# A change to a kernel

A Trainium2 kernel in raw Bass. Each change is traced through the code before it is run; then its result is given, and at the end why.

## The inputs

From the reference program:

~~~python
D_MODEL = 2048
BATCH = 1
SEQ = 256
DEPTH = 1
CHUNK = 64
Q_BLOCK = 128
MEM_LEN = 256
EPS = 1e-6
CONV_WIDTH = 1024
SHORT_CONV_K = 3
DIFF_HEADS = 8
DIFF_QK_DIM = 64
DIFF_V_DIM = 2 * DIFF_QK_DIM
DIFF_QK_WIDTH = DIFF_HEADS * 2 * DIFF_QK_DIM
DIFF_WIDTH = DIFF_HEADS * DIFF_V_DIM
CROSS_HEADS = 4
CROSS_HEAD_DIM = 256
CROSS_WIDTH = CROSS_HEADS * CROSS_HEAD_DIM
N_BRANCH = 3
D_FF = 5632
FFN_CONV_K = 3
IN_SPLITS = (CONV_WIDTH, CONV_WIDTH, CONV_WIDTH, DIFF_QK_WIDTH, DIFF_QK_WIDTH, DIFF_WIDTH, CROSS_WIDTH)
IN_WIDTH = sum(IN_SPLITS)
IN_OFFSETS = tuple(int(o) for o in np.cumsum(IN_SPLITS)[:-1])
kernel_name = "hybrid_gated_conv_diffattn_memxattn_block"
_drawn_inputs = setup_inputs
def setup_inputs(seed: int = 0) -> dict:
    key = jax.random.key(seed)
    ks = jax.random.split(key, 26)
    def nrm(k, shape, scale):
        return jax.random.normal(k, shape, jnp.float32) * scale
    def gain(k, shape):
        return 1.0 + 0.05 * jax.random.normal(k, shape, jnp.float32)
    L, D = DEPTH, D_MODEL
    return {
        "x": nrm(ks[0], (BATCH, SEQ, D), 1.0),
        "mem": nrm(ks[1], (BATCH, MEM_LEN, D), 1.0),
        "g_mix_pre": gain(ks[2], (L, D)),
        "w_in": nrm(ks[3], (L, D, IN_WIDTH), D ** -0.5),
        "w_gate": nrm(ks[4], (L, D, N_BRANCH * D), D ** -0.5),
        "b_gate": nrm(ks[5], (L, N_BRANCH * D), 0.02),
        "conv_w": nrm(ks[6], (L, SHORT_CONV_K, CONV_WIDTH), SHORT_CONV_K ** -0.5),
        "w_conv_out": nrm(ks[7], (L, CONV_WIDTH, D), CONV_WIDTH ** -0.5),
        "lambda_q1": nrm(ks[8], (L, DIFF_QK_DIM), 0.1),
        "lambda_k1": nrm(ks[9], (L, DIFF_QK_DIM), 0.1),
        "lambda_q2": nrm(ks[10], (L, DIFF_QK_DIM), 0.1),
        "lambda_k2": nrm(ks[11], (L, DIFF_QK_DIM), 0.1),
        "g_diff_sub": gain(ks[12], (L, DIFF_V_DIM)),
        "w_diff_out": nrm(ks[13], (L, DIFF_WIDTH, D), DIFF_WIDTH ** -0.5),
        "g_mem": gain(ks[14], (L, D)),
        "w_mem_kv": nrm(ks[15], (L, D, 2 * CROSS_WIDTH), D ** -0.5),
        "w_cross_out": nrm(ks[16], (L, CROSS_WIDTH, D), CROSS_WIDTH ** -0.5),
        "w_o": nrm(ks[17], (L, D, D), D ** -0.5),
        "g_mix_post": gain(ks[18], (L, D)),
        "g_ffn_pre": gain(ks[19], (L, D)),
        "w_up": nrm(ks[20], (L, D, 2 * D_FF), D ** -0.5),
        "ffn_conv_w": nrm(ks[21], (L, FFN_CONV_K, 2 * D_FF), FFN_CONV_K ** -0.5),
        "w_down": nrm(ks[22], (L, D_FF, D), D_FF ** -0.5),
        "g_ffn_post": gain(ks[23], (L, D)),
    }
def setup_inputs(seed=0):
    import zlib
    import numpy as np
    out = dict(_drawn_inputs(seed))
    spreads = {}
    factors = {'b_gate': 8.0, 'lambda_k1': 8.0, 'lambda_q2': 8.0, 'g_mem': 8.0}
    for name, (base, spread) in spreads.items():
        noise = np.random.default_rng([zlib.crc32(name.encode()), seed]).standard_normal(out[name].shape)
        drawn = base * np.exp(spread * noise) if base else spread * noise
        out[name] = __import__('jax').numpy.asarray(drawn.astype(out[name].dtype))
    for name, factor in factors.items():
        out[name] = (out[name] * factor).astype(out[name].dtype)
    return out
~~~

## The kernel

This version passes the check below. Parts that the changes do not touch are left out, as marked.

~~~python
from contextlib import ExitStack
import concourse.bass as bass
from concourse import mybir
F32 = mybir.dt.float32
F32R = mybir.dt.float32r
ALU = mybir.AluOpType
ACT = mybir.ActivationFunctionType
AX = mybir.AxisListType
P = 128
NT = 2
TOK = NT * P
CW = 512
BPC = CW // P
KB = 2
RING = 4
EPS = 1e-6
LAMBDA_INIT = 0.8 - 0.6 * 1.0
AHEAD = 1
MID = [(0, 0), (0, 1), (0, 2), (0, 3), (1, 0), (1, 1), (1, 2), (1, 3)]
SQ = 32
WARM = 6
def build_block_kernel(nc, x, mem, g_mix_pre, w_in, w_gate, b_gate, conv_w, w_conv_out,
                       lambda_q1, lambda_k1, lambda_q2, lambda_k2, g_diff_sub, w_diff_out,
                       g_mem, w_mem_kv, w_cross_out, w_o, g_mix_post,
                       g_ffn_pre, w_up, ffn_conv_w, w_down, g_ffn_post, out):
    D = x.shape[2]
    CONV = conv_w.shape[2]
    FF = w_down.shape[1]
    CROSS = w_cross_out.shape[1]
    DIFF = w_diff_out.shape[1]
    DH, DQK = 8, 64
    CH, CHD = 4, CROSS // 4
    DK = D // P
    HK = CONV // P
    FK = FF // P
    NCH = D // CW
    NUP = FF // CW
    GATE_OF = (0, 2, 1)
    assert x.shape[1] == TOK and mem.shape[1] == TOK and DIFF == DH * P and CONV == DIFF == CROSS
    in_cols = {"cb": 0, "cc": CONV, "cv": 2 * CONV, "dq": 3 * CONV, "dk": 4 * CONV, "dv": 5 * CONV, "xq": 6 * CONV}
    proj = [("mv", 0), ("mv", 1), ("mk", 0), ("mk", 1), ("xq", 0), ("xq", 1),
            ("cc", 0), ("cv", 0), ("cc", 1), ("cv", 1), ("cb", 0), ("cb", 1),
            ("dq", 0), ("dq", 1), ("dk", 0), ("dk", 1), ("dv", 0), ("dv", 1)]
    NP = len(proj)
    turned = [p for p in proj if p[0] in ("mk", "xq", "cv", "cb", "dq", "dk")]
    TI = {p: k for k, p in enumerate(turned)}
    X_COPY = [8, 13, 18, 23]
    X_LOAD = [8, 11, 14, 17]
    CROSS_STEP = 7
    T_MERGE = len(turned)
    CONVS = [p for p in turned if p[0] in ("cv", "cb")]
    R_MERGE = len(CONVS)
    MOVED = 16 * (P // SQ) ** 2
    CB = DK // KB
    OB = HK // KB
    DB = FK // KB
    DBV = -(-DB // RING) * RING
    SB = CB + OB
    N_BR = NP * CB
    N_O = N_BR + 3 * NCH * SB
    N_UP = N_O + NCH * CB
    N_DN = N_UP + 2 * NUP * CB
    E_BR = NP // 2
    E_O = E_BR + 3 * NCH
    E_UP = E_O + NCH // 2
    E_DN = E_UP + NUP
    with ExitStack() as ctx:
        def sem(name):
            return ctx.enter_context(nc.semaphore(name))
        K = 1024
        base = -(-nc.sbuf_base // 32) * 32
        CONST, CONST_SIZE = 48 * K, 3 * K + 512
        RA = CONST + CONST_SIZE
        RB = RA + 32 * K
        RD = RB + 32 * K
        RC = RD + 76 * K
# ... lines 77 to 83 stand in the diff
        def const(name, shape):
            n = 4
            for d in shape[1:]:
                n *= d
            o = cpos[0]
            cpos[0] += -(-n // 32) * 32
            assert cpos[0] <= CONST + CONST_SIZE
            return at(name, o, shape)
        ident = const("ident", [P, P])
        NV = 2 * DK + 3 * HK + 1
        gmem_v = const("gmem_v", [P, DK])
        vecs = const("vecs", [P, NV])
        up_taps = const("up_taps", [P, 3, 2 * FK])
        g_sub = const("g_sub", [P, 1])
        minus_half = const("minus_half", [P, NT])
        lam_dots = const("lam_dots", [P, 2])
        lam_exp = const("lam_exp", [P, 2])
        minus_lam = const("minus_lam", [P, 1])
        sq_mem = const("sq_mem", [P, NT])
        sq_x = const("sq_x", [P, NT])
        mean_sq = const("mean_sq", [P, NT])
        r_mem = const("r_mem", [P, NT])
        r_x = const("r_x", [P, NT])
        r_mix = const("r_mix", [P, NT])
        r_h2 = const("r_h2", [P, NT])
        r_out = const("r_out", [P, NT])
        sq_part = const("sq_part", [P, NT, NCH])
        sq_mix = const("sq_mix", [P, NT])
        sq_h2 = const("sq_h2", [P, NT])
        sq_part2 = const("sq_part2", [P, NT, NCH])
        sq_down = const("sq_down", [P, NT])
        top = const("top", [P, NT, 2])
        neg_top = const("neg_top", [P, NT, 2])
        psum_e = const("psum_e", [P, NT, 2])
        inv_e = const("inv_e", [P, NT, 2])
        lam_inv = const("lam_inv", [P, NT])
        sq_o = const("sq_o", [P, NT])
        ms_o = const("ms_o", [P, NT])
        r_o = const("r_o", [P, NT])
        table_warm = const("table_warm", [P, NT])
        g_pre_v, g_ffn_v = vecs[:, 0:DK], vecs[:, DK:2 * DK]
        taps_v = vecs[:, 2 * DK:2 * DK + 3 * HK]
        hT_hi = at("hT_hi", RA, [P, DK, TOK], F32R)
        hT_lo = at("hT_lo", RA + 16 * K, [P, DK, TOK], F32R)
        h2_hi, h2_lo = hT_hi, hT_lo
        y_down = at("y_down", RA, [P, NT, D])
        g_last = at("g_last", RA + 16 * K, [P, D])
        memT_hi = at("memT_hi", RB, [P, DK, TOK], F32R)
        memT_lo = at("memT_lo", RB + 16 * K, [P, DK, TOK], F32R)
        qT = at("qT", RB, [P, HK, TOK])
        kT = at("kT", RB + 8 * K, [P, HK, TOK])
        v_tok = at("v_tok", RB + 16 * K, [P, NT, DIFF])
        xqT = at("xqT", RB + 24 * K, [P, HK, TOK])
        mixT_hi = at("mixT_hi", RB, [P, DK, TOK], F32R)
        mixT_lo = at("mixT_lo", RB + 16 * K, [P, DK, TOK], F32R)
        mem_sb = at("mem_sb", RC, [P, NT, D])
        y_conv_hi = at("y_conv_hi", RC, [P, HK, TOK], F32R)
        y_conv_lo = at("y_conv_lo", RC + 8 * K, [P, HK, TOK], F32R)
        x_res = at("x_res", RC, [P, NT, D])
        x_sb = at("x_sb", RD, [P, NT, D])
# ... lines 144 to 188 left out
        kept_hi = [at(f"kept_hi{s}", RD + 16 * K + 4 * K * s, [P, KB, CW], F32R) for s in range(RING)] + w_hi
        kept_lo = [at(f"kept_lo{s}", RD + 44 * K + 4 * K * s, [P, KB, CW], F32R) for s in range(RING)] + w_lo
# ... lines 191 to 202 left out
        MID_T = [PS[:, 4 + p % 4, :].rearrange("p (b t) -> p b t", t=P) for p in range(len(MID))]
        TURN = PS[:, 4:6, :].rearrange("p b (c t) -> p (b c) t", t=TOK)
        SCORE = PS[:, 6:8, :]
        SCORE_T = PS[:, 6:8, :].rearrange("p b (c t) -> p (b c) t", t=TOK)
        mem_in = [sem(f"mem_in{g}") for g in range(NCH)]
        mem_first = sem("mem_first")
        x_in = [sem(f"x_in{g}") for g in range(NCH)]
        gmem_in, vec_in, lam_in, up_rows_in = (sem(n) for n in ("gmem_in", "vec_in", "lam_in", "up_rows_in"))
        bias_in, xres_in, gpost_in, glast_in = (sem(n) for n in ("bias_in", "xres_in", "gpost_in", "glast_in"))
        raw_in = [sem(f"raw_in{s}") for s in range(RING)]
        stream_pace = sem("stream_pace")
        norm_pace, act_pace = sem("norm_pace"), sem("act_pace")
        hi_ready = sem("hi_ready")
        lo_ready = sem("lo_ready")
        block_done = sem("block_done")
        evacuated = [sem("evacuated0"), sem("evacuated1")]
        ident_ready, zero_ready, const_turned, const_ready = (sem(n) for n in ("ident_ready", "zero_ready", "const_turned", "const_ready"))
        first_turned = sem("first_turned")
        first_hi = sem("first_hi")
        prep_turned, prep_hi, prep_lo = (sem(n) for n in ("prep_turned", "prep_hi", "prep_lo"))
        squares = sem("squares")
        rms_ready = sem("rms_ready")
        rms_mean = sem("rms_mean")
        lam_mul, lam_dot, lam_e, lam_ready = (sem(n) for n in ("lam_mul", "lam_dot", "lam_e", "lam_ready"))
        turned_done = sem("turned_done")
        turned_read = sem("turned_read")
        proj_in = sem("proj_in")
        merge_in = sem("merge_in")
        x_copied = sem("x_copied")
        x_moved_in = [sem("x_moved_in0"), sem("x_moved_in1")]
        tap0, tap1 = sem("tap0"), sem("tap1")
        yconv_hi, yconv_lo = sem("yconv_hi"), sem("yconv_lo")
        x_scores, x_top, x_exp, x_norm, x_inv = (sem(n) for n in ("x_scores", "x_top", "x_exp", "x_norm", "x_inv"))
        x_pT, x_pT_in, x_oT, x_hi, x_lo, x_max = (sem(n) for n in ("x_pT", "x_pT_in", "x_oT", "x_hi", "x_lo", "x_max"))
        d_qk, d_scores, d_mask, d_max, d_top, d_exp = (sem(n) for n in ("d_qk", "d_scores", "d_mask", "d_max", "d_top", "d_exp"))
        d_inv, d_scaled, d_a, d_a_in, d_aT, d_o = (sem(n) for n in ("d_inv", "d_scaled", "d_a", "d_a_in", "d_aT", "d_o"))
        d_o_in = sem("d_o_in")
        d_sq, d_ms, d_r, d_on, d_oT, d_hi, d_lo = (sem(n) for n in ("d_sq", "d_ms", "d_r", "d_on", "d_oT", "d_hi", "d_lo"))
        gate_ready, gated_sum, mix_hi = (sem(n) for n in ("gate_ready", "gated_sum", "mix_hi"))
        first_tile, mix_last = sem("first_tile"), sem("mix_last")
        mid_turned, mid_hi, mid_lo = (sem(n) for n in ("mid_turned", "mid_hi", "mid_lo"))
        up_out, up_turned, up_conv = (sem(n) for n in ("up_out", "up_squares", "up_conv"))
        up_in = [sem("up_in_gate"), sem("up_in_value")]
        mix_sq, mix_sum, x_new, h2_sq = (sem(n) for n in ("mix_sq", "mix_sum", "x_new", "h2_sq"))
        silu_done, prod_done, act_hi_done, act_lo_done = (sem(n) for n in ("silu_done", "prod_done", "act_hi_done", "act_lo_done"))
        down_first = sem("down_first")
        down_sq, down_y, down_sum, out_ready, out_stored = (sem(n) for n in ("down_sq", "down_y", "down_sum", "out_ready", "out_stored"))
        block = ctx.enter_context(nc.Block())
        def cols(w, k0, c0):
            return w[0, k0 * P:(k0 + KB) * P, bass.ds(c0, CW)].rearrange("(c p) n -> p c n", p=P)
        mix_order = ([(0, i) for i in range(CB - KB)] + [(1, i) for i in range(CB - KB)]
                     + [(c, i) for c in range(2) for i in range(CB - KB, CB)])
        def mix_block(c, i):
            return mix_order[CB * c + i] if c < 2 else (c, i)
        def gate_slot(j):
            return gate_conv[:, bass.ds(BPC * j, BPC), :]
        def value_slot(j):
            return value_conv[:, bass.ds(BPC * j, BPC), :]
        def gate_block(j, b):
            return gate_conv[:, bass.ds(BPC * j + b, 1), :].rearrange("p a t -> p (a t)")
# ... lines 263 to 270 stand in the diff
                if not isinstance(n, int) or n + i >= RING:
                    sp.wait_ge(lo_ready, n + i - RING + 1)
                    if not isinstance(n, int):
                        sp.sem_inc(stream_pace, 1)
                sp.dma_start(raw[i % RING][:], cols(w, k0, c0)).then_inc(raw_in[i % RING], 16)
            def mem_columns(c0, c1, landed):
                sp.dma_start(mem_sb[:, :, c0:c1], mem[0, :, c0:c1].rearrange("(t p) n -> p t n", p=P)).then_inc(landed, 16)
            def constants():
                for dst, src in ((vec_rows[0:DK, :], g_mix_pre[0].rearrange("(b p) -> b p", p=P)),
                                 (vec_rows[DK:2 * DK, :], g_ffn_pre[0].rearrange("(b p) -> b p", p=P)),
                                 (vec_rows[2 * DK:2 * DK + 3 * HK, :], conv_w[0].rearrange("k (b p) -> (k b) p", p=P)),
                                 (vec_rows[2 * DK + 3 * HK:NV, :], g_diff_sub)):
                    sp.dma_start(dst, src).then_inc(vec_in, 16)
                sp.dma_start(up_rows[0:2 * FK, :, :], ffn_conv_w[0].rearrange("k (b p) -> b k p", p=P)).then_inc(up_rows_in, 16)
                for n, l in enumerate((lambda_q1, lambda_k1, lambda_q2, lambda_k2)):
                    sp.dma_start(lam_rows[:, n, :], l[0].partition_broadcast(P)).then_inc(lam_in, 16)
            def move_cross(h, a):
                if a == 2:
                    sp.wait_ge(x_norm, h + 1)
                    if h:
                        sp.wait_ge(x_pT, h)
                for m in range(P // SQ):
                    sp.dma_start(p_moved[SQ * m:SQ * (m + 1), a, :, :].rearrange("p q n -> p (q n)"),
                                 p_stage[SQ * a:SQ * (a + 1), m, :, :].rearrange("p q n -> p (q n)")).then_inc(x_pT_in, 16)
            def move_squares_proj(c, a):
                k = TI[proj[c]]
                if a == 0:
                    sp.wait_ge(evacuated[c % 2], c // 2 + 1)
                    if k:
                        sp.wait_ge(turned_done, k)
                    else:
                        sp.wait_ge(x_copied, NCH)
                        sp.wait_ge(squares, 4)
                for m in range(P // SQ):
                    sp.dma_start(proj_moved[SQ * m:SQ * (m + 1), a, :, :].rearrange("p q n -> p (q n)"),
                                 proj_stage[SQ * a:SQ * (a + 1), m, :, :, :].rearrange("p b t n -> p (b t n)")).then_inc(proj_in, 16)
            def move_diff(q, a):
                if a == 2:
                    sp.wait_ge(d_a, q + 1)
                    if not isinstance(q, int):
                        sp.sem_inc(stream_pace, 1)
                    if not (isinstance(q, int) and q == 0):
                        sp.wait_ge(d_aT, q)
                        if not isinstance(q, int):
                            sp.sem_inc(stream_pace, 1)
                for m in range(P // SQ):
                    sp.dma_start(a_moved[SQ * m:SQ * (m + 1), a, :, :].rearrange("p q n -> p (q n)"),
                                 a_stage[SQ * a:SQ * (a + 1), m, :, :].rearrange("p q n -> p (q n)")).then_inc(d_a_in, 16)
            def move_heads(half, a):
                if a == 0:
                    sp.wait_ge(d_on, NCH * (half + 1))
                for m in range(P // SQ):
                    sp.dma_start(o_moved[SQ * m:SQ * (m + 1), a, :, :].rearrange("p q n -> p (q n)"),
                                 o_stage[SQ * a:SQ * (a + 1), m, :, :, :].rearrange("p h t n -> p (h t n)")).then_inc(d_o_in, 16)
            for c, (name, half) in enumerate(proj):
                for i in range(CB):
                    if c == 0 and i == 0:
                        mem_columns(0, KB * P, mem_first)
                    if name == "mk":
                        load(c * CB, i, w_mem_kv, i * KB, half * CW)
                    elif name == "mv":
                        load(c * CB, i, w_mem_kv, i * KB, CROSS + half * CW)
                    else:
                        load(c * CB, i, w_in, i * KB, in_cols[name] + half * CW)
# ... lines 335 to 348 left out
            def moves(r, j, q, i):
                if isinstance(j, int):
# ... lines 351 to 354 left out
            def move_merged(j, a):
                if a == 0:
                    sp.wait_ge(gated_sum, NCH + j + 1)
                    if not isinstance(j, int):
                        sp.sem_inc(stream_pace, 1)
                    sp.wait_ge(turned_done, T_MERGE + j)
                    if not isinstance(j, int):
                        sp.sem_inc(stream_pace, 1)
                for m in range(P // SQ):
                    sp.dma_start(merge_moved[SQ * m:SQ * (m + 1), a, :, :].rearrange("p q n -> p (q n)"),
                                 merge_stage[SQ * a:SQ * (a + 1), m, :, :, :].rearrange("p b t n -> p (b t n)")).then_inc(merge_in, 16)
            def branch_step(r, j):
                q = NCH * r + j
                n = N_BR + SB * q
                for i in range(CB):
                    load(n, i, w_gate, i * KB, GATE_OF[r] * D + j * CW)
                    moves(r, j, q, i)
                    if r == 1 and isinstance(j, int) and j == 0 and i in (5, 7):
                        t = (5, 7).index(i)
                        sp.wait_ge(block_done, N_BR + SB * NCH)
                        sp.dma_start(x_res[:, t, :], x[0, t * P:(t + 1) * P, :]).then_inc(xres_in, 16)
                    if i == 4:
                        sp.wait_ge(evacuated[0], E_BR + q)
                        if not isinstance(q, int):
                            sp.sem_inc(stream_pace, 1)
                        sp.dma_start(bias_bc[:], b_gate[0, bass.ds(GATE_OF[r] * D + j * CW, CW)].partition_broadcast(P)).then_inc(bias_in, 16)
                for i in range(OB):
                    load(n, CB + i, (w_conv_out, w_cross_out, w_diff_out)[r], i * KB, j * CW)
                    if r == 2 and not isinstance(j, int):
                        move_merged(j - 1, i)
                    moves(r, j, q, CB + i)
            for r in range(3):
                branch_step(r, 0)
                if r == 2:
                    sp.wait_ge(block_done, N_BR + SB * 2 * NCH)
                    sp.dma_start(g_post[:], g_mix_post[0, :].partition_broadcast(P)).then_inc(gpost_in, 16)
                if r == 1:
                    branch_step(r, 1)
                with sp.Fori(1 + (r == 1), NCH) as j:
                    branch_step(r, j)
            for j in range(NCH):
                for i in range(CB):
                    c, kb = mix_block(j, i)
                    load(N_O + j * CB, i, w_o, kb * KB, c * CW)
                    if 0 <= CB * j + i - 7 < P // SQ:
                        move_merged(NCH - 1, CB * j + i - 7)
            def move_squares(j, half, a):
                if a == 0:
                    sp.wait_ge(up_out, 2 * j + half + 1)
                    if not isinstance(j, int):
                        sp.sem_inc(stream_pace, 1)
                    if not (isinstance(j, int) and j == 0):
                        sp.wait_ge(up_turned, 2 * j + half - 1)
                        if not isinstance(j, int):
                            sp.sem_inc(stream_pace, 1)
                for m in range(P // SQ):
                    sp.dma_start(up_moved[half][SQ * m:SQ * (m + 1), a, :, :].rearrange("p q n -> p (q n)"),
                                 up_stage[half][SQ * a:SQ * (a + 1), m, :, :, :].rearrange("p b t n -> p (b t n)")).then_inc(up_in[half], 16)
            def up_step(j, jp):
                for half in range(2):
                    for i in range(CB):
                        load(N_UP + 2 * CB * j, half * CB + i, w_up, i * KB, half * FF + j * CW)
                        if jp is not None and i < P // SQ:
                            move_squares(jp, half, i)
            up_step(0, None)
# ... lines 420 to 428 stand in the diff
                        elif CB <= i < CB + P // SQ:
                            move_squares(NUP - 1, 1, i - CB)
                    if i == 6 and isinstance(j, int):
                        sp.wait_ge(block_done, N_DN)
                        sp.dma_start(g_last[:], g_ffn_post[0, :].partition_broadcast(P)).then_inc(glast_in, 16)
            down_chunk(0)
            with sp.Fori(1, NCH) as j:
                down_chunk(j)
            for t in range(NT):
                for g in range(NCH):
                    sp.wait_ge(out_ready, NCH * t + g + 1)
                    sp.dma_start(out[0, t * P:(t + 1) * P, g * CW:(g + 1) * CW],
                                 y_down[:, t, g * CW:(g + 1) * CW]).then_inc(out_stored, 16)
            sp.wait_ge(out_stored, 16 * NT * NCH)
        @block.gpsimd
        def _(pool):
            nc.gpsimd.memset(ident[:], 0.0).then_inc(zero_ready, 1)
            nc.gpsimd.memset(minus_half[:], -0.5).then_inc(zero_ready, 1)
            pool.wait_ge(zero_ready, 2)
            nc.gpsimd.affine_select(out=ident[:], in_=ident[:], compare_op=ALU.not_equal, fill=1.0, base=0,
                                    pattern=[[-1, P]], channel_multiplier=1).then_inc(ident_ready, 1)
            rms_count = [0]
            def rms(dst, sums, width, n=NT):
                nc.gpsimd.tensor_scalar(mean_sq[:, 0:n], sums, 1.0 / width, EPS, ALU.mult, ALU.add).then_inc(rms_mean, 1)
                rms_count[0] += 1
                pool.wait_ge(rms_mean, rms_count[0])
                nc.gpsimd.tensor_tensor(dst, mean_sq[:, 0:n], minus_half[:, 0:n], ALU.pow).then_inc(rms_ready, 1)
                pool.wait_ge(rms_ready, rms_count[0])
            pool.wait_ge(squares, 2)
            rms(r_mem[:], sq_mem[:], D)
            def move_x(g):
                pool.wait_ge(x_copied, g + 1)
                if g >= 2:
                    pool.wait_ge(prep_turned, NCH + g - 1)
                for a in range(P // SQ):
                    for m in range(P // SQ):
                        pool.dma_start(x_moved[g % 2][SQ * m:SQ * (m + 1), a, :, :].rearrange("p q n -> p (q n)"),
                                       x_stage[g % 2][SQ * a:SQ * (a + 1), m, :, :, :].rearrange("p b t n -> p (b t n)")).then_inc(x_moved_in[g % 2], 16)
            for g in range(NCH):
                move_x(g)
            pool.wait_ge(squares, 4)
            rms(r_x[:], sq_x[:], D)
            def head_rows(h):
                if not (isinstance(h, int) and h == 0):
                    pool.wait_ge(d_scores, h)
                nc.gpsimd.tensor_copy(qk_head[:, 0, :], qT[:, bass.ds(h, 1), :])
                nc.gpsimd.tensor_copy(qk_head[:, 1, :], kT[:, bass.ds(h, 1), :]).then_inc(d_qk, 1)
            def head_norm(h):
                pool.wait_ge(d_sq, h + 1)
                pool.sem_inc(norm_pace, 1)
                nc.gpsimd.tensor_scalar(ms_o[:], sq_o[:], 1.0 / P, EPS, ALU.mult, ALU.add).then_inc(d_ms, 1)
                pool.wait_ge(d_ms, h + 1)
                nc.gpsimd.tensor_tensor(r_o[:], ms_o[:], minus_half[:], ALU.pow).then_inc(d_r, 1)
                pool.wait_ge(d_r, h + 1)
            pool.wait_ge(turned_done, T_MERGE)
            pool.wait_ge(x_lo, CH)
            head_rows(0)
            with pool.Fori(1, DH) as h:
                head_rows(h)
                head_norm(h - 1)
            head_norm(DH - 1)
            for t in range(NT):
                pool.wait_ge(mix_sum, t + 1)
                rms(r_mix[:, t:t + 1], sq_mix[:, t:t + 1], D, 1)
            pool.wait_ge(h2_sq, 1)
            rms(r_h2[:], sq_h2[:], D)
            for t in range(NT):
                pool.wait_ge(down_sum, t + 1)
                rms(r_out[:, t:t + 1], sq_down[:, t:t + 1], D, 1)
        @block.scalar
        def _(act):
            act.dma_start(gmem_rows[0:DK, :], g_mem[0].rearrange("(b p) -> b p", p=P)).then_inc(gmem_in, 16)
            act.sem_inc(down_sq, AHEAD)
            act.sem_inc(hi_ready, 1)
# ... lines 503 to 509 stand in the diff
            def prepare(G, g, src, gains, dst, blocks=range(BPC)):
                if blocks[0] == 0 and G == 0:
                    act.wait_ge(first_turned, 1)
                else:
                    act.wait_ge(prep_turned, G + 1)
                for b in blocks:
                    last = nc.scalar.activation(dst[:, BPC * g + b, :], src[:, b, :], ACT.Copy,
                                                scale=gains[:, BPC * g + b:BPC * g + b + 1])
                    if b % KB == KB - 1:
                        last.then_inc(prep_hi, 1)
            def row_squares(n, src, dst, t):
                if n:
                    act.wait_ge(squares, n)
                nc.scalar.activation(junk_wide[:], src[:, t, :], ACT.Square, accum_out=dst[:, t:t + 1]).then_inc(squares, 1)
            def evacuate(c, n_end, dst, scale):
                act.wait_ge(block_done, n_end)
                for t in range(NT):
                    last = nc.scalar.activation(dst[:, t, :], ACC[c % 2][:, t, :], ACT.Copy, scale=scale[:, t:t + 1])
                last.then_inc(evacuated[c % 2], 1)
            def after_projection(c):
                name, half = proj[c]
                s = slice(half * CW, (half + 1) * CW)
                n_end = (c + 1) * CB
                if c == 0:
                    act.wait_ge(rms_ready, 1)
                if c == 4:
                    act.wait_ge(rms_ready, 2)
                if name == "mv":
                    evacuate(c, n_end, mv_tok[:, :, s], r_mem)
                elif name == "dv":
                    evacuate(c, n_end, v_tok[:, :, s], r_x)
                elif name == "cc":
                    if half:
                        act.wait_ge(evacuated[(c - 1) % 2], (c - 1) // 2 + 1)
                    evacuate(c, n_end, cc_sb, r_x)
                elif name != "cv":
                    if TI[proj[c]]:
                        act.wait_ge(proj_in, MOVED * TI[proj[c]])
                    scale = r_mem if name == "mk" else r_x
                    act.wait_ge(block_done, n_end)
                    for t in range(NT):
                        last = nc.scalar.activation(proj_stage[:, :, :, t, :], ACC[c % 2][:, t, :].rearrange("p (b m n) -> p m b n", b=BPC, n=SQ),
                                                    ACT.Copy, scale=scale[:, t:t + 1])
                    last.then_inc(evacuated[c % 2], 1)
            def first_tap(k, dst, taps):
                act.wait_ge(turned_done, k + 1)
                for b in range(BPC):
                    last = nc.scalar.activation(dst[:, b, :], proj_ch[:, b, :], ACT.Copy, scale=taps[b])
                last.then_inc(tap0, 1)
            def cross_exp(h):
                act.wait_ge(x_top, h + 1)
                for t in range(NT):
                    last = nc.scalar.activation(p_cross[:, t, :], PS[:, 6, t * TOK:(t + 1) * TOK], ACT.Exp,
                                                bias=neg_top[:, 0, t:t + 1], scale=CHD ** -0.5,
                                                accum_out=psum_e[:, 0, t:t + 1])
                last.then_inc(x_exp, 1)
            def move_cross(h, a):
                for m in range(P // SQ):
                    act.dma_start(p_moved[SQ * m:SQ * (m + 1), a, :, :].rearrange("p q n -> p (q n)"),
# ... lines 569 to 632 left out
            def merge_hi(j, src):
                act.wait_ge(turned_done, T_MERGE + j + 1)
                nc.scalar.activation(mixT_hi[:, bass.ds(BPC * j, BPC), :], src, ACT.Copy, scale=0.5).then_inc(mix_hi, 1)
            def branch_step(r, j, jp):
                q = NCH * r + j
                n = N_BR + SB * q
                for i in range(SB):
                    split(n, i)
                    if i == 3 and isinstance(q, int) and q == 0:
                        after_projection(NP - 1)
                    if i == 10 and r == 2 and jp is not None:
                        merge_hi(jp, merge_turned[:])
                    first = isinstance(j, int) and j == 0
                    if i == 0 and not (first and r == 0) and (first or r < 2):
# ... lines 647 to 651 left out
                    if isinstance(j, int) and (r, j, i) in ((1, 1, 9), (2, 0, 8)):
# ... lines 653 to 655 left out
                    if r < 2 and i in (7, 8):
                        if i == 7:
                            act.wait_ge(d_a, q + 1)
                            if not isinstance(q, int):
                                act.sem_inc(act_pace, 1)
                            if not (isinstance(q, int) and q == 0):
                                act.wait_ge(d_aT, q)
                                if not isinstance(q, int):
                                    act.sem_inc(act_pace, 1)
# ... lines 665 to 694 left out
            def split_kept(n, i, fresh=False):
                act.wait_ge(raw_in[i % RING], 4 * n + 16 * (i // RING + 1))
                if not (fresh and i < RING):
                    act.wait_ge(block_done, n + i - 2 * RING + 1)
                nc.scalar.activation(kept_hi[i][:], raw[i % RING][:], ACT.Copy).then_inc(hi_ready, 1)
# ... lines 700 to 748 left out
            def up_evacuate(j, half):
                act.wait_ge(block_done, N_UP + CB * (2 * j + half + 1))
                if isinstance(j, int) and j == 0:
# ... lines 752 to 758 left out
            def up_first_tap(j, half, dst):
                act.wait_ge(up_turned, 2 * j + half + 1)
                if not isinstance(j, int):
                    act.sem_inc(act_pace, 1)
                for b in range(BPC):
                    last = nc.scalar.activation(dst(j, b), turned_ch[:, b, :], ACT.Copy,
                                                scale=up_taps[:, 2, bass.ds(half * FK + BPC * j + b, 1)])
                last.then_inc(tap0, 1)
            def gate_done(j, i):
# ... lines 768 to 771 left out
                if i == 6:
                    act.wait_ge(up_conv, 2 * j + 1)
                    if not isinstance(j, int):
                        act.sem_inc(act_pace, 1)
                    nc.scalar.activation(gate_slot(j), gate_slot(j), ACT.Silu).then_inc(silu_done, 1)
            def value_done(j, i):
                if i == 3:
                    up_first_tap(j, 1, value_block)
                if i == 7:
                    act.wait_ge(prod_done, AHEAD + j + 1)
                    if not isinstance(j, int):
                        act.sem_inc(act_pace, 1)
                    nc.scalar.activation(act_hi[:, bass.ds(BPC * j, BPC), :], value_slot(j), ACT.Copy).then_inc(act_hi_done, 1)
            def up_step(j, jp):
                n = N_UP + 2 * CB * j
                if jp is None:
# ... lines 788 to 792 left out
                for i in range(CB):
                    split(n, CB + i)
                    if jp is not None:
# ... lines 796 to 801 left out
            def down_squares(jp):
                act.wait_ge(block_done, N_DN + DBV * (jp + 1))
                for t in range(NT):
                    act.wait_ge(down_sq, AHEAD + NT * jp + t)
                    nc.scalar.activation(down_junk[:], PS[:, bass.ds(NT * jp + t, 1), :].rearrange("p a n -> p (a n)"), ACT.Square,
                                         accum_out=sq_part2[:, t, bass.ds(jp, 1)]).then_inc(down_sq, 1)
            def down_chunk(j, jp):
                for i in range(DB):
                    split(N_DN + DBV * j, i, down_landed(j, i), 1 if i < DB - 1 else 1 + DBV - DB)
                    if jp is None:
# ... lines 812 to 819 left out
            for t in range(NT):
                if t == 0:
                    act.wait_ge(down_first, 1)
                else:
                    act.wait_ge(block_done, N_DN + DBV * NCH)
# ... lines 825 to 828 left out
        def _(dve):
            def split(n, i, inc=1):
                dve.wait_ge(hi_ready, n + i + 1)
                nc.vector.tensor_tensor(w_lo[i % RING][:], raw[i % RING][:], w_hi[i % RING][:].bitcast(F32),
                                        ALU.subtract).then_inc(lo_ready, inc)
# ... lines 834 to 842 left out
            dve.sem_inc(prod_done, AHEAD)
            dve.sem_inc(act_lo_done, AHEAD)
            dve.wait_ge(const_turned, 1)
            nc.vector.tensor_copy(gmem_v[:], PS[:, 0, 0:DK]).then_inc(const_ready, 1)
            dve.wait_ge(raw_in[0], 16)
            nc.vector.tensor_copy(w_hi[0][:], raw[0][:]).then_inc(first_hi, 1)
            dve.wait_ge(first_hi, 1)
            nc.vector.tensor_tensor(w_lo[0][:], raw[0][:], w_hi[0][:].bitcast(F32), ALU.subtract).then_inc(lo_ready, 1)
# ... lines 851 to 980 left out
            def gate_product(r, jp, q_prev):
                dve.wait_ge(block_done, N_BR + SB * (q_prev + 1))
                dve.wait_ge(gate_ready, q_prev + 1)
                first = r == 0
                for t in range(NT):
                    dst = merged[:, t, bass.ds(jp * CW, CW)] if first else gated[:, t, :]
# ... lines 987 to 989 left out
                if not first:
                    dve.wait_ge(evacuated[1], E_BR + q_prev + 1)
                    m = merged[:, :, bass.ds(jp * CW, CW)]
                    if r == 2:
                        dve.wait_ge(turned_done, T_MERGE + jp)
                    if r == 2:
                        for t in range(NT):
                            for b in range(BPC):
                                last = nc.vector.tensor_tensor(merge_stage[:, :, b, t, :],
                                                               merged[:, t, bass.ds(jp * CW + b * P, P)].rearrange("p (m n) -> p m n", n=SQ),
# ... lines 1000 to 1009 left out
            def merge_lo(j, src):
                dve.wait_ge(mix_hi, j + 1)
                nc.vector.scalar_tensor_tensor(out=mixT_lo[:, bass.ds(BPC * j, BPC), :].rearrange("p a t -> p (a t)"),
                                               in0=src.rearrange("p a t -> p (a t)"), scalar=0.5,
                                               in1=mixT_hi[:, bass.ds(BPC * j, BPC), :].bitcast(F32).rearrange("p a t -> p (a t)"),
                                               op0=ALU.mult, op1=ALU.subtract).then_inc(turned_read, 1)
            def branch_step(r, j, rp, jp):
                q = NCH * r + j
                n = N_BR + SB * q
                for i in range(SB):
                    split(n, i)
                    if i == 3 and rp is not None:
# ... lines 1022 to 1026 left out
                    if i == 2 and rp is not None and rp < 2:
                        if isinstance(j, int) and (r, j) == (1, 1):
                            dve.wait_ge(d_o_in, MOVED)
                        dve.wait_ge(d_r, q)
                        for t in range(NT):
                            last = nc.vector.tensor_scalar(o_stage[:, :, bass.ds(jp, 1), t, :].rearrange("p m h n -> p m (h n)"),
# ... lines 1033 to 1035 left out
                    if isinstance(j, int):
# ... lines 1037 to 1047 left out
                    if r < 2:
# ... lines 1049 to 1072 left out
                        if i == 10:
                            dve.wait_ge(d_a_in, MOVED * (q + 1))
                            if not (isinstance(q, int) and q == 0):
# ... lines 1076 to 1079 left out
                    if i == 11:
                        dve.wait_ge(block_done, n + CB)
                        dve.wait_ge(bias_in, 16 * (q + 1))
                        if rp is not None:
# ... lines 1084 to 1096 left out
            def split_kept(n, i):
                dve.wait_ge(hi_ready, n + i + 1)
                nc.vector.tensor_tensor(kept_lo[i][:], raw[i % RING][:], kept_hi[i][:].bitcast(F32), ALU.subtract).then_inc(lo_ready, 1)
# ... lines 1100 to 1123 left out
            def up_turn(j, half):
                dve.wait_ge(up_in[half], 16 * (P // SQ) ** 2 * (j + 1))
                if not (isinstance(j, int) and 2 * j + half == 0):
# ... lines 1127 to 1130 left out
            def up_tap(j, half, dst, m, done):
                for b in range(BPC):
                    d = dst(j, b)
                    last = nc.vector.scalar_tensor_tensor(out=d[:, 2 - m:TOK], in0=turned_ch[:, b, 0:TOK - 2 + m],
                                                          scalar=up_taps[:, m, bass.ds(half * FK + BPC * j + b, 1)],
# ... lines 1136 to 1146 left out
            def value_done(j, i):
# ... lines 1148 to 1159 left out
                if i == 7:
                    dve.wait_ge(act_hi_done, j + 1)
                    nc.vector.tensor_tensor(act_lo[:, bass.ds(BPC * j, BPC), :], value_slot(j),
                                            act_hi[:, bass.ds(BPC * j, BPC), :].bitcast(F32), ALU.subtract).then_inc(act_lo_done, 1)
# ... lines 1164 to 1215 left out
            def up_step(j, jp):
                n = N_UP + 2 * CB * j
                if jp is None:
# ... lines 1219 to 1223 left out
                for i in range(CB):
                    split(n, CB + i)
                    if jp is not None:
# ... lines 1227 to 1230 left out
            def down_out(jp):
                dve.wait_ge(down_sq, AHEAD + NT * (jp + 1))
                for t in range(NT):
                    last = nc.vector.tensor_tensor(y_down[:, t, bass.ds(jp * CW, CW)],
                                                   PS[:, bass.ds(NT * jp + t, 1), :].rearrange("p a n -> p (a n)"),
                                                   g_last[:, bass.ds(jp * CW, CW)], ALU.mult)
                last.then_inc(down_y, 1)
            def down_chunk(j, jp):
                for i in range(DB):
                    split(N_DN + DBV * j, i, 1 if i < DB - 1 else 1 + DBV - DB)
                    if jp is None:
# ... lines 1242 to 1264 left out
        def _(pe):
            def multiply(n, i, nblk, hi, lo, acc, inc=1, kb=None):
                pe.wait_ge(lo_ready, n + i + 1)
                for c in range(KB):
                    k = KB * (i if kb is None else kb) + c
                    first, last_k = k == 0, k == KB * nblk - 1
                    for t in range(NT):
                        s = slice(t * P, (t + 1) * P)
                        o = acc(t)
                        a_hi, a_lo, b_hi, b_lo = hi[:, k, s], lo[:, k, s], w_hi[i % RING][:, c, :], w_lo[i % RING][:, c, :]
                        nc.tensor.matmul(o, a_hi, b_hi, start=first, stop=False)
# ... lines 1276 to 1345 left out
            def branch_step(r, j, jp):
# ... lines 1347 to 1349 left out
                for i in range(SB):
# ... lines 1351 to 1358 left out
                    if r < 2:
# ... lines 1360 to 1366 left out
                        if i == 9:
                            pe.wait_ge(d_aT, q + 1)
                            if isinstance(q, int) and q == 0:
                                pe.wait_ge(evacuated[1], E_BR)
                            v0, v1 = (v_tok[:, kb, bass.ds(q * P, P)] for kb in range(2))
# ... lines 1372 to 1374 left out
            def multiply_out(n, i, hi, lo):
                pe.wait_ge(lo_ready, n + i + 1)
                for c in range(KB):
                    k = KB * (i - CB) + c
                    for t in range(NT):
                        s = slice(t * P, (t + 1) * P)
                        nc.tensor.matmul(ACC[1][:, t, :], hi[:, k, s], w_hi[i % RING][:, c, :], start=k == 0, stop=False)
                        nc.tensor.matmul(ACC[1][:, t, :], hi[:, k, s], w_lo[i % RING][:, c, :], start=False, stop=False)
                        last = nc.tensor.matmul(ACC[1][:, t, :], lo[:, k, s], w_hi[i % RING][:, c, :], start=False, stop=k == HK - 1)
# ... lines 1384 to 1390 left out
            def middle_turn(p):
# ... lines 1392 to 1397 left out
                for b in range(BPC):
                    c0 = (BPC * g + b) * P
                    last = nc.tensor.transpose(MID_T[p][:, b, :], x_res[:, t, c0:c0 + P], ident[:])
                last.then_inc(mid_turned, 1)
            def by_tile(n, a_hi, a_lo, acc, ready, after):
                for t in range(NT):
                    s = slice(t * P, (t + 1) * P)
                    for i in range(CB):
                        if t == 0:
                            pe.wait_ge(lo_ready, n + i + 1)
# ... lines 1408 to 1443 left out
            def up_step(j, jp):
                n = N_UP + 2 * CB * j
                if jp is None:
# ... lines 1447 to 1459 left out
            def last_blocks():
                n = N_DN + DBV * (NCH - 1)
                for t in range(NT):
                    o, s = PS[:, NT * (NCH - 1) + t, :], slice(t * P, (t + 1) * P)
                    for i in range(DB - RING, DB):
                        if t == 0:
                            pe.wait_ge(lo_ready, n + i + 1)
                        for c in range(KB):
                            k = KB * i + c
                            b_hi, b_lo = w_hi[i % RING][:, c, :], w_lo[i % RING][:, c, :]
# ... lines 1470 to 1472 left out
                        if t:
                            last.then_inc(block_done, 1 if i < DB - 1 else 1 + DBV - DB)
                        elif i == DB - 1:
                            last.then_inc(down_first, 1)
            def down_chunk(j, blocks, acc):
                for i in blocks:
                    if isinstance(j, int) and j == 0 and i % 2 == 0:
                        pe.wait_ge(act_lo_done, AHEAD + i // 2 + 1)
                    multiply(N_DN + DBV * j, i, DB, act_hi, act_lo, acc, 1 if i < DB - 1 else 1 + DBV - DB)
            pe.wait_ge(up_out, 2 * NUP - 1)
            down_chunk(0, range(DB), lambda t: PS[:, t, :])
            pe.wait_ge(up_out, 2 * NUP)
            with pe.Fori(1, NCH - 1) as j:
                down_chunk(j, range(DB), lambda t: PS[:, bass.ds(NT * j + t, 1), :].rearrange("p a n -> p (a n)"))
            down_chunk(NCH - 1, range(DB - RING), lambda t: PS[:, NT * (NCH - 1) + t, :])
            last_blocks()
_INS = ['x', 'mem', 'g_mix_pre', 'w_in', 'w_gate', 'b_gate', 'conv_w', 'w_conv_out', 'lambda_q1', 'lambda_k1',
        'lambda_q2', 'lambda_k2', 'g_diff_sub', 'w_diff_out', 'g_mem', 'w_mem_kv', 'w_cross_out', 'w_o',
        'g_mix_post', 'g_ffn_pre', 'w_up', 'ffn_conv_w', 'w_down', 'g_ffn_post']
# ... lines 1492 to 1506 left out
~~~

## The check

Each version is built for the chip and then run in the instruction-level simulator with its race detector on. The run must end, and the outputs must be finite and agree with the reference within bounds. A version can fail by a data race, a semaphore race, a deadlock, NaN or inf, wrong values, a read of memory that it has not written, or a refusal by the build. The simulator fills memory that was never written with NaN and refuses most reads of bytes that still belong to an earlier tile. The race detector takes semaphore waits and drains, with what follows from them, as order. Queue order serves between TensorE's matmuls and transposes, except in the row-tile case below; on another engine it does not order a compute instruction's write after an earlier compute instruction's read, whatever the distance. It also counts as data races, when nothing orders them, two engines on one PSUM bank and 32-partition quadrant, reads included; two matmuls from different row tiles of one tiling mode into one bank and quadrant; and two Pool instructions in which different Q7 cores both read or both write the same 16 partitions, the cores being counted from each operand's start partition. A wait on an engine's compute instruction covers its earlier compute instructions. Most reads of SBUF or PSUM bytes last written under another tensor's name are refused, padding included.

## Change 1, to the kernel above

~~~diff
--- before.py
+++ after.py
@@ -77,7 +77,9 @@
         ctx.enter_context(nc.sbuf_tensor("arena", [P, (RC + 16 * K) // 4], F32))
         def at(name, offset, shape, dt=F32):
             return nc.alloc_sbuf_tensor_at(name, shape, dt, offset=base + offset)
-        raw = [at(f"raw{s}", 4 * K * s, [P, KB, CW]) for s in range(RING)]
+        raw_ring = at("raw_ring", 0, [P, RING * KB, CW])
+        raw = [raw_ring[:, KB * s:KB * (s + 1), :] for s in range(RING)]
+        raw_pair = [raw_ring[:, 2 * KB * s:2 * KB * (s + 1), :] for s in range(RING // 2)]
         w_hi = [at(f"w_hi{s}", 16 * K + 4 * K * s, [P, KB, CW], F32R) for s in range(RING)]
         w_lo = [at(f"w_lo{s}", 32 * K + 4 * K * s, [P, KB, CW], F32R) for s in range(RING)]
         cpos = [CONST]
@@ -263,8 +265,9 @@
         def value_block(j, b):
             return value_conv[:, bass.ds(BPC * j + b, 1), :].rearrange("p a t -> p (a t)")
         def down_landed(j, i):
-            per_chunk = len(range(i % RING, DB, RING))
-            return 4 * N_DN + 16 * (j * per_chunk + i // RING + 1)
+            first = i // 2 * 2
+            per_chunk = len(range(first % RING, DB, RING))
+            return 4 * N_DN + 16 * (j * per_chunk + first // RING + 1)
         @block.sync
         def _(sp):
             def load(n, i, w, k0, c0):
@@ -420,9 +423,16 @@
             up_step(1, 0)
             with sp.Fori(2, NUP) as j:
                 up_step(j, j - 1)
+            def load_pair(n, i, c0):
+                sp.wait_ge(lo_ready, n + i + 2 - RING)
+                if not isinstance(n, int):
+                    sp.sem_inc(stream_pace, 1)
+                sp.dma_start(raw_pair[i % RING // 2][:],
+                             w_down[0, i * KB * P:(i + 2) * KB * P, bass.ds(c0, CW)].rearrange("(c p) n -> p c n", p=P)).then_inc(raw_in[i % RING], 16)
             def down_chunk(j):
                 for i in range(DB):
-                    load(N_DN + DBV * j, i, w_down, i * KB, j * CW)
+                    if i % 2 == 0:
+                        load_pair(N_DN + DBV * j, i, j * CW)
                     if isinstance(j, int) and j == 0:
                         if i < P // SQ:
                             move_squares(NUP - 1, 0, i)
@@ -503,7 +513,10 @@
             act.wait_ge(zero_ready, 2)
             nc.scalar.activation(table_warm[:], minus_half[:], ACT.Exp)
             def split(n, i, landed=None, inc=1):
-                act.wait_ge(raw_in[i % RING], 4 * n + 16 * (i // RING + 1) if landed is None else landed)
+                if landed is None:
+                    act.wait_ge(raw_in[i % RING], 4 * n + 16 * (i // RING + 1))
+                else:
+                    act.wait_ge(raw_in[i % RING // 2 * 2], landed)
                 if not isinstance(n, int) or n + i >= RING:
                     act.wait_ge(block_done, n + i - RING + 1)
                 nc.scalar.activation(w_hi[i % RING][:], raw[i % RING][:], ACT.Copy).then_inc(hi_ready, inc)
~~~

### Trace

1. The hunks, in order.
   - Allocation: four tensors `raw0..raw3` at offsets 0, 4K, 8K and 12K become one `raw_ring` of [P, 8, 512] F32 at offset 0. `raw[s]` and `raw_pair[s]` are slices of it.
   - `down_landed`: the threshold is now computed from the even `first` of each pair.
   - SP: a new `load_pair` fills two ring slots, with one wait on `lo_ready` and one +16 on `raw_in[i % RING]`. `down_chunk` calls it on even i only.
   - ACT `split`: when `landed` is given, it waits on `raw_in[i % RING // 2 * 2]`.

2. Constants: DK=16, CB=8, HK=8, OB=4, SB=12, NP=18. N_BR=144, N_O=144+144=288, N_UP=288+32=320, NUP=11, N_DN=320+176=496. FK=44, DB=22, DBV=24. The base 4·N_DN is 1984, which is 124 loads of 16 on each of the four semaphores.

3. Layout. `raw_ring` takes 8·512·4 = 16384 bytes per partition, offsets 0 to 16K, and `w_hi0` starts at 16K. `raw[s]` covers middle indices 2s and 2s+1, so it begins at byte 4K·s, as before. `raw_pair[0]` covers indices 0..3 (slots 0 and 1) and `raw_pair[1]` covers 4..7 (slots 2 and 3). The total does not grow. Do writers and readers still agree on the tensor name? `load` writes through `raw[...]`, `load_pair` through `raw_pair[...]`, and ACT and DVE read through `raw[...]`; all are `raw_ring`. The former separate names would have clashed with a pair write, and the single name removes that. The printed uses of `raw` are all `raw[..][:]`, a plain full slice. Uses in left-out lines cannot be judged.

4. Shape of the new DMA. The source is rows i·256 to (i+2)·256, which is 512 rows; split as (c p) this gives c=4, p=128, n=512. The destination is [128, 4, 512]. At i=20 the rows end at 22·256=5632=FF, inside the weight. Row c=0,1 lands in the even slot and holds block i; c=2,3 lands in the odd slot and holds rows (i+1)·256 onward, block i+1. `multiply` uses k = 2i+c, so the rows match. Outermost dim 128 and 2 KiB runs: about 512 rows in all, far from the 65,535 limit per engine in "DMA: Bandwidth & Descriptors".

5. Can the pair overwrite a slot still being read? `load_pair` waits `lo_ready >= n+i-2`. The DVE split of block b brings the count to b+1, so this means block n+i-3 is split, the last user of the odd slot; block n+i-4, of the even slot, was split earlier.
   - j=0, i=0: waits 494, block 493 split; slots 0 and 1 held 492 and 493.
   - j=0, i=2: waits 496, block 495; slots 2 and 3 held 494 and 495.
   - j=0, i=4: waits 498, blocks 0 and 1 of the chunk.
   - j=1, i=0: n=520, waits 518. After block 20 of chunk 0 the count is 496+21=517; block 21 adds 1+24-22=3, giving 520. So 518 is met only after block 21 in slot 1. Block 20 used slot 0.
   - j=1, i=2: waits 520, and slots 2 and 3 held blocks 18 and 19. Met.
   - j=3, i=20: n=568, waits 586: blocks 0..17 split.
   ACT also reads `raw`. The DVE split waits `hi_ready >= n+i+1`, incremented by the ACT copy itself, so `lo_ready` covers that read too.

6. Does ACT wait for the right landing? `i % RING // 2 * 2` parses as ((i%4)//2)·2: 0,0,2,2. The DMA increments `raw_in[i % RING]` for even i: 0 or 2. On index 0 a chunk has pairs 0,4,...,20, six; on index 2 it has 2,6,...,18, five. `per_chunk` is len(range(0,22,4))=6 and len(range(2,22,4))=5.
   - j=0, i=0 and 1: 1984+16=2000, first pair.
   - j=0, i=21: first=20, 1984+16·6=2080, sixth increment.
   - j=1, i=0: 1984+16·7=2096, seventh.
   - j=1, i=3: first=2, 1984+16·(5+0+1)=2080 on index 2, sixth there.
   - j=3, i=20: 1984+16·(18+6)=2368, the 24th.
   All exact.

7. Can two DMAs in flight fill one threshold? The Trainium skill's DMA page warns that a shared semaphore with two DMAs in flight lets early completions stand in for a late one. The next user of `raw_in[0]` after pair 0 is pair 4, issued after `lo_ready >= n+2`, which follows the ACT splits of blocks 0 and 1 and hence both waits on 2000. At the chunk boundary pair 0 of j=1 follows the split of block 21, after its wait on 2080. For the up phase, block 492's wait at 1984 precedes its split. Never two in flight on one semaphore. `raw_in[1]` and `raw_in[3]` stop at 1984, and no printed down split waits on them.

8. Deadlock: is the stricter wait circular? Loading the pair at even i now needs block i-3 split rather than i-4. The split of i-3 depends on earlier loads and on PE finishing block i-7, which is below both. `last_blocks` holds `block_done` for blocks 18..21 until t=1 but needs all four splits first; ACT split 21 waits `block_done >= n+18`, given by block 17, and `load_pair(20)` waits for the split of 17. No cycle.

9. The moves interleaved in j=0. `move_squares(10,0,a)` follows i=0..3. Its last part, a=3, is issued at i=3; the strictest wait before it was load(3): 496, and is now pair 2: 496. For half 1, a=3 at i=11 came after load(11): 504; now after pair 10: 504. So a consumer needing all `MOVED` parts meets the same gate. At even i, block i+1 is now loaded before the move at i. `g_last` at i=6 still runs: the test lies outside the even-only condition.

10. Dynamic j: `load_pair` keeps the wait followed by `sp.sem_inc(stream_pace, 1)` and then the DMA, as `load` does. For j=0 the wait is a plain number and unconditional, positive at 494. No printed wait reads `stream_pace`, so fewer increments change nothing visible.

11. Weighing. The riskiest access is the pair write at a chunk start into slot 1 while block 21 of the previous chunk may be unread. It is closed by `sp.wait_ge(lo_ready, n + i + 2 - RING)` with the last split's increment of 3. Semaphore indices, counts and rows agree in every trip traced. What remains open is only use of `raw` in unseen lines. The forecast is that the version passes.

Verdict before the run: it passes the check (chance of passing: 91 in 100).

### Result

The version passed the check.

## Why change 1 passed

A near version read memory that it had not written, or went out of bounds:

~~~text
RuntimeError: Attempt to read data for sbuf tensor raw0_49 (id: 7) accessed memory that's potentially conflicting with
  - raw_pair0_53 (line 79, 
~~~

From that version to this one:

~~~diff
--- before.py
+++ after.py
@@ -78,6 +78,7 @@
         def at(name, offset, shape, dt=F32):
             return nc.alloc_sbuf_tensor_at(name, shape, dt, offset=base + offset)
-        raw = [at(f"raw{s}", 4 * K * s, [P, KB, CW]) for s in range(RING)]
-        raw_pair = [at(f"raw_pair{s}", 8 * K * s, [P, 2 * KB, CW]) for s in range(RING // 2)]
+        raw_ring = at("raw_ring", 0, [P, RING * KB, CW])
+        raw = [raw_ring[:, KB * s:KB * (s + 1), :] for s in range(RING)]
+        raw_pair = [raw_ring[:, 2 * KB * s:2 * KB * (s + 1), :] for s in range(RING // 2)]
         w_hi = [at(f"w_hi{s}", 16 * K + 4 * K * s, [P, KB, CW], F32R) for s in range(RING)]
         w_lo = [at(f"w_lo{s}", 32 * K + 4 * K * s, [P, KB, CW], F32R) for s in range(RING)]
~~~

The near version places `raw0` to `raw3` and `raw_pair0`, `raw_pair1` over the same bytes. `load_pair` writes through `raw_pair[i % RING // 2]`, while the ACT and DVE splits read `raw[i % RING][:]`. The message names a read of `raw0_49` that conflicts with `raw_pair0_53`. The deciding rule is the check's own: most reads of SBUF or PSUM bytes last written under another tensor's name are refused. The message does not name the reader; likely it is the ACT copy in `split` for the first down block. In the passing version both lists are slices of the one tensor `raw_ring`, so writer and reader share a name. Byte addresses are the same in both versions, so the failure concerns names only.

Order is the other risk. A pair overwrites two slots, and the odd one was used last by block n+i-3. `sp.wait_ge(lo_ready, n + i + 2 - RING)` requires that block's split. At a chunk start, n=520, it asks for 518, while block 20 leaves the count at 517, so block 21 must be split. That DVE split itself waits on `hi_ready`, which covers the ACT read. The landing wait uses index 0 or 2 with six or five pairs per chunk, matching the increments.

The trace in hindsight. The forecast was right. Step 3 decided the naming question: it saw that pair writes under a separate name would have clashed and that the single `raw_ring` removes this, which is what the near version's message shows. Steps 5 to 7 close the overwrite and the landing counts; 494, 518, 2000, 2080, 2096 and 2368 all recount correctly. The doubt left in step 3, other uses of `raw` in left-out lines, is settled for the simulator by the pass. Whether the pair load behaves the same on a chip was not run.

To carry over. When one DMA is widened to fill two adjacent ring slots, check that the wide write and the narrow reads go through one tensor name, and that its wait covers the last reader of the later slot, at chunk boundaries too.
